# A change to a kernel

A Trainium2 kernel in raw Bass. Each change is traced through the code before it is run; then its result is given, and at the end why.

## The inputs

From the reference program:

~~~python
D_MODEL = 1024
BATCH = 1
SEQ = 1024
DEPTH = 1
DEC_BATCH = 8
DEC_SEQ = 8
PAST_LEN = 4096
PAGE_SIZE = 128
N_META = 16
MLA_HEADS = 8
MLA_Q_RANK = 256
MLA_KV_RANK = 128
MLA_NOPE = 64
MLA_ROPE = 32
MLA_V = 64
MLA_WIDTH = MLA_HEADS * MLA_V
MLA_SCALE = (MLA_NOPE + MLA_ROPE) ** -0.5
ROPE_THETA = 10000.0
Q_BLOCK = 128
HG_HEADS = 4
HG_DK = 128
HG_DV = 128
HG_WIDTH = HG_HEADS * HG_DV
HG_CHUNK = 64
N_EXPERTS = 64
TOP_K = 8
D_EXPERT = 256
D_SHARED = 256
ROUTED_SCALE = 2.5
MOE_BLOCK = 128
NORM_EPS = 1e-6
ALPHA = (2.0 * DEPTH) ** 0.25
BETA = (8.0 * DEPTH) ** -0.25
IN_SPLITS = (MLA_Q_RANK, MLA_KV_RANK, MLA_ROPE, HG_HEADS * HG_DK, HG_HEADS * HG_DK,
             HG_WIDTH, HG_WIDTH, D_MODEL, D_MODEL)
D_IN = MLA_Q_RANK + MLA_KV_RANK + MLA_ROPE + 2 * HG_HEADS * HG_DK + 2 * HG_WIDTH + 2 * D_MODEL
kernel_name = 'hybrid_mla_hgrn2_moe_step'
~~~

The reference program's inputs, by name, type and shape:

~~~text
x_prompt: float32 [1, 1024, 1024]
x_sample: float32 [8, 8, 1024]
cache_mla_ckv: float32 [1, 320, 128, 128]
cache_mla_krope: float32 [1, 320, 128, 32]
state_hgrn: float32 [1, 8, 4, 128, 128]
page_table: int32 [8, 32]
meta_tokens: float32 [16, 1024]
hg_lb_logits: float32 [2, 512]
w_in: float32 [1, 1024, 4512]
q_norm: float32 [1, 256]
kv_norm: float32 [1, 128]
w_uq: float32 [1, 256, 768]
w_uk: float32 [1, 128, 8, 64]
w_uv: float32 [1, 128, 8, 64]
hg_norm: float32 [1, 128]
w_br_mla: float32 [1, 512, 1024]
w_br_hg: float32 [1, 512, 1024]
w_out: float32 [1, 1024, 1024]
ln1_g: float32 [1, 1024]
ln1_b: float32 [1, 1024]
router_w: float32 [1, 1024, 64]
router_bias: float32 [1, 64]
w_exp_gate: float32 [1, 64, 1024, 256]
w_exp_up: float32 [1, 64, 1024, 256]
w_exp_down: float32 [1, 64, 256, 1024]
w_sh_gate: float32 [1, 1024, 256]
w_sh_up: float32 [1, 1024, 256]
w_sh_down: float32 [1, 256, 1024]
ln2_g: float32 [1, 1024]
ln2_b: float32 [1, 1024]
~~~

## The kernel

This version passes the check below. Parts that the changes do not touch are left out, as marked.

~~~python
import concourse.bass as bass
from concourse import mybir
from contextlib import ExitStack
import numpy as np
F32 = mybir.dt.float32
F32R = mybir.dt.float32r
BF16 = mybir.dt.bfloat16
I32 = mybir.dt.int32
ALU = mybir.AluOpType
ACT = mybir.ActivationFunctionType
AX = mybir.AxisListType
DM, SEQ, N_META, SAMPLES, NEW, PAST, PAGE = 1024, 1024, 16, 8, 8, 4096, 128
# ... lines 13 to 22 left out
T = TP + TS
NT = -(-T // 128)
# ... lines 25 to 27 left out
CH = T // NCH
KD = DM // 128
# ... lines 30 to 35 left out
C_GB = C_GA + DM
D_IN = C_GB + DM
# ... lines 38 to 42 left out
def rows(i):
    return 128 if i < NT - 1 else LAST
# ... lines 45 to 47 left out
    def take(self, *shape):
        n = int(np.prod(shape))
        v = self.tensor[:, self.at:self.at + n]
        self.at += n
        assert self.at <= self.words, (self.at, self.words)
        if len(shape) == 2:
            v = v.rearrange("p (a b) -> p a b", a=shape[0])
        if len(shape) == 3:
            v = v.rearrange("p (a b c) -> p a b c", a=shape[0], b=shape[1])
        if len(shape) == 4:
            v = v.rearrange("p (a b c d) -> p a b c d", a=shape[0], b=shape[1], c=shape[2])
        return v
class Steps:
    def __init__(self, eng, sem):
        self.eng, self.sem, self.n = eng, sem, 0
# ... lines 63 to 71 left out
def stage_latents(nc, S, I, O):
    arena, split, PS = S.arena, S.split, S.psum
    HI, LO = 0, 1
    QK, RING = KD // 4, 6
# ... lines 76 to 79 left out
    raw = S.early[:, 0:RING * QK * CH].rearrange("p (r n) -> p r n", r=RING)
    early = Arena(S.raw, RAW)
# ... lines 82 to 93 left out
    sem = S.sem
# ... lines 95 to 120 left out
    def quarter(q):
        return raw[:, q % RING].rearrange("p (k t) -> p k t", k=QK)
# ... lines 123 to 310 left out
    arena, PS, sem = S.arena, S.psum, S.sem
# ... lines 312 to 539 left out
def stage_sample_attention(nc, S, I, O):
    arena, PS, sem = S.arena, S.psum, S.sem
# ... lines 542 to 611 left out
    def _(sp):
# ... lines 613 to 619 left out
        S.inputs_in = [S.keep(f"h_r{q}") for q in range(3)]
        for q, src in enumerate((I["w_rows"][:, 0:KD * 128], I["x_tiles"][0], I["w_rows"][:, KD * 128:2 * KD * 128])):
            sp.dma_start(S.raw[:, KD * 128 * q:KD * 128 * (q + 1)], src).then_inc(S.inputs_in[q], 16)
# ... lines 623 to 893 left out
def stage_recurrence_inputs(nc, S, I, O):
    arena, split, PS, sem = S.arena, S.split, S.psum, S.sem
# ... lines 896 to 898 left out
    RING = 3
    x = [split.take(KD, T) for _ in (HI, LO)]
    w = split.take(4, 2, KD * 128)
    raw = S.raw.rearrange("p (r n) -> p r n", r=RING)
# ... lines 903 to 915 left out
    def loaded(piece):
        v = raw[:, number[piece] % RING]
# ... lines 918 to 923 left out
    def _(sp):
        for q, (kind, p) in enumerate(pieces):
# ... lines 926 to 937 left out
            sp.dma_start(raw[:, q % RING], src).then_inc(raw_in[q % RING], 16)
# ... lines 939 to 1056 left out
def stage_recurrence(nc, S, I, O):
    arena, PS, sem = S.arena, S.psum, S.sem
# ... lines 1059 to 1089 left out
    squared, ms_ready, rooted, rinv_ready, hg_ready, t_full, t_copied = (sem("r_" + x) for x in ("sq", "ms", "rt", "ri", "hg", "tf", "tc"))
    kz_ready, state_out = sem("r_kz"), S.keep("r_out")
    S.state_out, S.merge_in = state_out, [S.keep(f"m_r{j}") for j in range(3)]
# ... lines 1093 to 1100 left out
    def _(sp):
# ... lines 1102 to 1105 left out
        sp.dma_start(S.raw[:, 0:4 * 128], I["w_merge"][0][:, KD * 128:(KD + 4) * 128]).then_inc(S.merge_in[0], 16)
        sp.dma_start(S.raw[:, (KD + 4) * 128:(2 * KD + 4) * 128], I["w_merge"][0][:, 0:KD * 128]).then_inc(S.merge_in[1], 16)
# ... lines 1108 to 1137 left out
    def _(pe):
# ... lines 1139 to 1202 left out
        def turn_out(c, n=128):
# ... lines 1204 to 1208 left out
            ins.then_inc(t_full, 1)
# ... lines 1210 to 1260 left out
    def _(act):
# ... lines 1262 to 1286 left out
        def keep_out(c, n=128):
            act.wait_ge(t_full, c + 1)
# ... lines 1289 to 1462 left out
def stage_merge(nc, S, I, O):
    arena, split, PS, sem = S.arena, S.split, S.psum, S.sem
    HI, LO = 0, 1
    BR, RING, WR = 4, 3, 3
    J = 2 * KD
    GATE, WORDS = KD * 128, (KD + BR) * 128
# ... lines 1469 to 1472 left out
    raw = [S.raw[:, 0:WORDS], S.raw[:, WORDS:2 * WORDS], arena.take(1, WORDS)[:, 0]]
# ... lines 1474 to 1477 left out
    S.wout_in = sem("m_wout")
# ... lines 1479 to 1488 left out
    def loaded(piece):
        v = raw[number[piece] % RING]
# ... lines 1491 to 1506 left out
    def _(sp):
        for q, piece in enumerate(pieces):
# ... lines 1509 to 1520 left out
            if kind == "w" and a in (8, 12, 16, 20):
# ... lines 1522 to 1524 left out
                sp.dma_start(S.wout[:, k:k + 2].rearrange("p k n -> p (k n)"), I["w_out"][:, DM * k:DM * (k + 2)]).then_inc(S.wout_in, 16)
# ... lines 1526 to 1614 left out
            dve.wait_ge(rows_hi, 2 * n + e + 1)
            dve.tensor_tensor(b[:, e, LO], rows_of(n, e), b[:, e, HI].bitcast(F32), ALU.subtract).then_inc(rows_lo, 1)
        def unit(u):
            n, j = u // J, u % J
            out = S.merged[:, j // 2, CH * n:CH * (n + 1)]
            dve.wait_ge(sig_ready, u + 1)
            dve.wait_ge(branch_full, u + 1)
            if j % 2 == 0:
                dve.tensor_tensor(out, sg[:, u % 2], branch_bank(u), ALU.mult).then_inc(gated, 1)
                dve.wait_ge(gated, u + 1)
                dve.tensor_copy(sg[:, u % 2, 0:1], sg[:, u % 2, 0:1]).then_inc(unit_done, 1)
            else:
                dve.tensor_tensor(sg[:, u % 2], sg[:, u % 2], branch_bank(u), ALU.mult).then_inc(gated, 1)
                dve.wait_ge(gated, u + 1)
                dve.tensor_tensor(out, out, sg[:, u % 2], ALU.add).then_inc(unit_done, 1)
        part_rows(0, 0)
        part_piece("wb", 0)
        part_piece("wg", 0)
        part_piece("x", 0)
        part_piece("x", 1)
        part_rows(0, 1)
        part_piece("w", 1)
        for u in range(NCH * J):
            n, j = u // J, u % J
            if j < J - 2:
                unit(u)
                if u + 2 < NCH * J:
                    part_piece("w", u + 2)
            elif n + 1 < NCH:
                if j == J - 2:
                    part_piece("w", u + 2)
                else:
                    part_piece("x", 2 * n + 2)
                    part_piece("x", 2 * n + 3)
                    unit(u - 1)
                    part_rows(n + 1, 0)
                    unit(u)
                    part_rows(n + 1, 1)
                    part_piece("w", u + 2)
            else:
                unit(u)
    S.close(block)
def stage_route(nc, S, I, O):
    arena, PS, sem = S.arena, S.psum, S.sem
    mark = arena.at
    wout = S.wout
    x, gb = S.x_pair, S.gain_bias
    shared_in = sem("o_sh")
    wr = arena.take(KD, EXPERTS)
    bias, eoff, ones, pid = arena.take(EXPERTS), arena.take(EXPERTS), arena.take(MINIS // 2), arena.take(2)
    one = ones[:, 0:EXPERTS]
    stats, mv = arena.take(2, 12), arena.take(2, 4)
    score, biased, left, sel, rank, place = (arena.take(2, EXPERTS) for _ in range(6))
    top = arena.take(2, 8)
    sums = arena.take(2, 2)
    spill = arena.take(2 * TOPK, EXPERTS)
    slot = arena.take(2, TOPK)
    slot_i = arena.take(2, TOPK).bitcast(I32)
    entry = arena.take(2, TOPK, 2)
    token = arena.take(NT).bitcast(I32)
    sel_b = S.early[:, 4 * DM:4 * DM + NT * EXPERTS // 2].bitcast(BF16).rearrange("p (i e) -> p i e", i=NT)
    before, before_b = arena.take(128), arena.take(64).bitcast(BF16)
    ones_b = arena.take(64).bitcast(BF16)
    over = arena.take(2, EXPERTS)
    ob, row0, cols = arena.take(EXPERTS), arena.take(2, EXPERTS), arena.take(2, 8)
# ... lines 1680 to 1686 stand in the diff
    scattered = [scattered, sem("o_sc1")]
    own_s, count_full, cols_ready, tab_full = sem("o_own"), sem("o_cf"), sem("o_cr"), sem("o_tabf")
# ... lines 1689 to 1694 stand in the diff
    wd_in, full, gate_free = sem("d_wd"), sem("d_full"), sem("d_free")
    sig_ready, h_ready, row_full, y_ready = (sem("d_" + n) for n in ("sg", "hr", "rf", "yr"))
    xg_zero, quartered, X = sem("d_xz"), sem("d_qt"), S.X
    y_out = X.stored
    def bank3(g):
        return PS[:, 3 * (g % 2):3 * (g % 2) + NCH, 0:CH]
    def mixed(i):
        return S.merged[:, 0:KS, 128 * i:128 * i + rows(i)]
    def col3(v):
        return v.rearrange("p (n c) -> p n c", n=NCH)
    block = S.block()
    @block.sync
    def _(sp):
        sp.dma_start(wr.rearrange("p k n -> p (k n)"), I["router_w"]).then_inc(w_in, 16)
        for dst, name in ((gb[:, 0], "ln1_g"), (gb[:, 1], "ln1_b"), (bias, "router_bias"), (eoff, "c_eoff"), (pid[:, 0:1], "c_pid"),
                          (token, "c_token"), (before, "c_before"), (evens[0:1], "c_evens")):
            sp.dma_start(dst, I[name]).then_inc(c_in, 16)
        for i in range(NT):
            if i >= 2:
                sp.wait_ge(sum_ready, i - 1)
            sp.dma_start(x[0:rows(i), i % 2], I["x_rows"][128 * i:128 * i + rows(i)]).then_inc(x_in[i % 2], 16)
        sp.dma_start(S.w_shared.rearrange("p j k n -> p (j k n)"), I["w_shared"]).then_inc(shared_in, 16)
        for i in range(NT):
            if i == NT - 1:
# ... lines 1719 to 1727 stand in the diff
        for s in range(2):
            sp.wait_ge(scattered[s], 16 * TOPK * ((NT + 1 - s) // 2))
        sp.dma_start(words(X.ent_main), slots[0:MAIN]).then_inc(X.ent_in, 16)
        for q in range(4):
            sp.dma_start(words(X.ent_rest[REST * q:REST * (q + 1)]), slots[MAIN:CAP]).then_inc(X.ent_in, 16)
# ... lines 1733 to 1739 stand in the diff
            pool.wait_ge(entry_ready, i + 1)
            for k in range(TOPK):
                pool.indirect_dma_start(out=S.table, out_offset=bass.IndirectOffsetOnAxis(ap=slot_i[0:rows(i), i % 2, k:k + 1], axis=0),
# ... lines 1743 to 1749 stand in the diff
            pool.memset(X.xg_rest[:, n], 0.0).then_inc(xg_zero, 1)
        pool.wait_ge(X.ent_in, 16 * 5)
        pool.wait_ge(quartered, 4)
        pool.wait_ge(xg_zero, 4)
        for n in range(2):
            pool.tensor_copy(X.gi[:, n, 0:2].bitcast(I32), X.ent_main[:, n].bitcast(I32)).then_inc(X.gi_ready, 1)
            pool.tensor_copy(X.gi[:, n, 2:4].bitcast(I32), X.ent_rest[:, n].bitcast(I32)).then_inc(X.gi_ready, 1)
            pool.wait_ge(X.gi_ready, 2 * n + 2)
            for hf, (dst, src, last_row) in enumerate(((X.xg, S.x1_dram, T - 1), (X.xg_rest, X.x1_quarters, 4 * T - 1))):
                pool.indirect_dma_start(out=dst[:, n], out_offset=None, in_=src,
                                        in_offset=bass.IndirectOffsetOnAxis(ap=X.gi[:, n, 2 * hf:2 * hf + 1].bitcast(I32), axis=0),
                                        bounds_check=last_row, oob_is_err=False).then_inc(X.xg_in[n], 16)
            pool.tensor_copy(X.wi[:, n, 0:1], X.ent_main[:, n, 1:2]).then_inc(X.wi_ready[n], 1)
            pool.tensor_copy(X.wi[0:2 * REST, n, 1:2], X.ent_rest[0:2 * REST, n, 1:2]).then_inc(X.wi_ready[n], 1)
    @block.tensor
    def _(pe):
        def mix(i):
            r = rows(i)
            if i >= 2:
                pe.wait_ge(sum_ready, i - 1)
            for c in range(2):
                for k in range(KS, KD):
                    pe.matmul(PS[0:r, 2 * (i % 2) + c], S.merged[:, k, 128 * i:128 * i + r], wout[:, k, 512 * c:512 * (c + 1)],
                              start=(k == KS), stop=False)
            pe.wait_ge(m_parted, i + 1)
            for c in range(2):
                cut = slice(512 * c, 512 * (c + 1))
                for k in range(KS):
                    if i == 0 and c == 0:
                        pe.wait_ge(w_parted, k + 1)
                    hi, lo = m_hi[:, i % 2, k, 0:r], m_lo[:, i % 2, k, 0:r]
                    bank = PS[0:r, 2 * (i % 2) + c]
                    pe.matmul(bank, hi, w_hi[:, k, cut], start=False, stop=False)
                    pe.matmul(bank, hi, w_lo[:, k, cut], start=False, stop=False)
                    ins = pe.matmul(bank, lo, w_hi[:, k, cut], start=False, stop=(k == KS - 1))
            ins.then_inc(mix_full, 1)
        def turn(i):
            r = rows(i)
            pe.wait_ge(x1_ready, i + 1)
            for g in range(2):
                if i:
                    pe.wait_ge(t_copied[g], i)
                for k in range(4):
                    ins = pe.transpose(PS[:, 4 + g, 128 * k:128 * k + r], S.x1[i][0:r, 512 * g + 128 * k:512 * g + 128 * (k + 1)], S.ident[0:r, 0:r])
                ins.then_inc(t_full, 1)
        def route(i):
            r = rows(i)
            pe.wait_ge(t_copied[0], i + 1)
            pe.wait_ge(t_copied[1], i + 1)
            if i:
                pe.wait_ge(score_ready, i)
            for k in range(KD):
                ins = pe.matmul(PS[0:r, 6, 0:EXPERTS], S.xT[:, k, 128 * i:128 * i + r], wr[:, k], start=(k == 0), stop=(k == KD - 1))
            ins.then_inc(logit_full, 1)
        def places(i):
            r = rows(i)
            pe.wait_ge(sel_ready, i + 1)
            if i:
                pe.wait_ge(entry_ready, i)
            for j in range(i):
                pe.matmul(PS[0:r, 7, 0:EXPERTS], ones_b[:, 0:r], sel_b[:, j], start=(j == 0), stop=False)
            pe.matmul(PS[0:r, 7, 0:EXPERTS], before_b[0:r, 0:r], sel_b[0:r, i], start=(i == 0), stop=True).then_inc(place_full, 1)
        def shared(g, n):
            f, j = g // 2, g % 2
# ... lines 1814 to 1853 left out
        ins.then_inc(tab_full, 1)
        pe.wait_ge(h_ready, 1)
        for n in range(NCH):
            shared(3, n)
        pe.wait_ge(wd_in, 16)
        pe.wait_ge(h_ready, 2)
        for i in range(NT):
            r = rows(i)
            if i >= 4:
                pe.wait_ge(y_ready, i - 3)
            for c in range(2):
                for f in range(2):
                    ins = pe.matmul(PS[0:r, 2 * (i % 4) + c], hT[:, f, 128 * i:128 * i + r], wd[:, f, 512 * c:512 * (c + 1)],
                                    start=(f == 0), stop=(f == 1))
            ins.then_inc(row_full, 1)
    def copy_back(eng, g, i, copy):
        eng.wait_ge(t_full, 2 * i + g + 1)
        copy(S.xT[:, 4 * g:4 * g + 4, 128 * i:128 * i + rows(i)],
             PS[:, 4 + g].rearrange("p (k t) -> p k t", k=4)[:, :, 0:rows(i)]).then_inc(t_copied[g], 1)
    @block.scalar
    def _(act):
        def round_rows(i):
            if i >= 2:
                act.wait_ge(mix_full, i - 1)
            act.copy(m_hi[:, i % 2, :, 0:rows(i)], mixed(i)).then_inc(m_rounded, 1)
        act.wait_ge(S.wout_in, 64)
        for k in range(KS):
            act.copy(w_hi[:, k], wout[:, k]).then_inc(w_rounded, 1)
        round_rows(0)
        for i in range(NT + 1):
            if i + 1 < NT:
                round_rows(i + 1)
            if i:
                copy_back(act, 0, i - 1, act.copy)
            if i < NT:
                r = rows(i)
                act.wait_ge(var_ready, i + 1)
                act.activation(mv[0:r, i % 2, 1:2], mv[0:r, i % 2, 1:2], ACT.Sqrt).then_inc(rooted, 1)
            if i:
                r = rows(i - 1)
                act.wait_ge(logit_full, i)
                if i > 2:
                    act.wait_ge(entry_ready, i - 2)
                act.activation(score[0:r, (i - 1) % 2], PS[0:r, 6, 0:EXPERTS], ACT.Sigmoid).then_inc(score_ready, 1)
        for f in range(2):
            act.wait_ge(full, 2 * f + 1)
            if f:
                act.wait_ge(h_ready, 1)
            act.activation(col3(sg), bank3(0), ACT.Sigmoid).then_inc(sig_ready, 1)
    @block.vector
    def _(dve):
        own = Steps(dve, own_s)
        def part_rows(i):
            dve.wait_ge(m_rounded, i + 1)
            dve.tensor_tensor(m_lo[:, i % 2, :, 0:rows(i)], mixed(i), m_hi[:, i % 2, :, 0:rows(i)].bitcast(F32), ALU.subtract).then_inc(m_parted, 1)
        for k in range(KS):
            dve.wait_ge(w_rounded, k + 1)
            dve.tensor_tensor(w_lo[:, k], wout[:, k], w_hi[:, k].bitcast(F32), ALU.subtract).then_inc(w_parted, 1)
        part_rows(0)
        dve.wait_ge(c_in, 16 * 8)
        dve.tensor_copy(before_b, before).then_inc(bf_ready, 1)
        dve.memset(ones_b, 1.0).then_inc(bf_ready, 1)
        own.link(dve.memset(ones, 1.0))
        def norm(i):
            r, s = rows(i), i % 2
# ... lines 1919 to 1924 stand in the diff
            own.did(dve.bn_stats(stats[0:r, s, 0:6], y[:, 0:512]))
            own.link(dve.bn_stats(stats[0:r, s, 6:12], y[:, 512:1024]))
            own.link(dve.bn_aggr(mv[0:r, s, 0:2], stats[0:r, s]))
            dve.tensor_scalar(mv[0:r, s, 1:2], mv[0:r, s, 1:2], EPS, None, ALU.add).then_inc(var_ready, 1)
            dve.wait_ge(rooted, i + 1)
            own.link(dve.reciprocal(mv[0:r, s, 2:3], mv[0:r, s, 1:2]))
            own.link(dve.tensor_scalar(y, y, mv[0:r, s, 0:1], mv[0:r, s, 2:3], ALU.subtract, ALU.mult))
            own.link(dve.tensor_tensor(y, y, gb[0:r, 0], ALU.mult))
            dve.tensor_tensor(y, y, gb[0:r, 1], ALU.add).then_inc(x1_ready, 1)
        def choose(i):
            r, s = rows(i), i % 2
            dve.wait_ge(score_ready, i + 1)
            if i >= 2:
                dve.wait_ge(scattered[s], 16 * TOPK * (i // 2))
            own.link(dve.tensor_tensor(biased[0:r, s], score[0:r, s], bias[0:r], ALU.add))
            own.link(dve.max(top[0:r, s], biased[0:r, s]))
            own.link(dve.match_replace(left[0:r, s], top[0:r, s], biased[0:r, s], -3e38))
            own.link(dve.tensor_tensor(sel[0:r, s], left[0:r, s], biased[0:r, s], ALU.not_equal))
            dve.tensor_copy(sel_b[0:r, i], sel[0:r, s]).then_inc(sel_ready, 1)
            own.did(dve.tensor_tensor_scan(rank[0:r, s], one[0:r], sel[0:r, s], 0.0, ALU.mult, ALU.add))
            own.link(dve.scalar_tensor_tensor(left[0:r, s], score[0:r, s], 1.0, sel[0:r, s], ALU.mult, ALU.mult, accum_out=sums[0:r, s, 0:1]))
            own.did(dve.tensor_tensor(rank[0:r, s], rank[0:r, s], sel[0:r, s], ALU.mult))
            own.link(dve.reciprocal(sums[0:r, s, 1:2], sums[0:r, s, 0:1]))
            own.link(dve.tensor_scalar(left[0:r, s], left[0:r, s], sums[0:r, s, 1:2], ROUTED_SCALE, ALU.mult, ALU.mult))
        def enter(i):
            r, s = rows(i), i % 2
            dve.wait_ge(place_full, i + 1)
            own.link(dve.scalar_tensor_tensor(place[0:r, s], PS[0:r, 7, 0:EXPERTS], float(EXPERTS), eoff[0:r], ALU.mult, ALU.add))
            own.settle()
            for k in range(TOPK):
                own.did(dve.scalar_tensor_tensor(spill[0:r, k], rank[0:r, s], float(k + 1), place[0:r, s], ALU.is_equal, ALU.mult,
                                                 accum_out=slot[0:r, s, k:k + 1]))
                own.did(dve.scalar_tensor_tensor(spill[0:r, TOPK + k], rank[0:r, s], float(k + 1), left[0:r, s], ALU.is_equal, ALU.mult,
                                                 accum_out=entry[0:r, s, k, 1:2]))
            own.did(dve.tensor_copy(entry[0:r, s, :, 0].bitcast(I32), token[0:r, i:i + 1].to_broadcast([r, TOPK])))
            own.settle()
            dve.tensor_copy(slot_i[0:r, s], slot[0:r, s]).then_inc(entry_ready, 1)
        def shared_gate(f):
            dve.wait_ge(sig_ready, f + 1)
            dve.tensor_tensor(col3(sg), col3(sg), bank3(0), ALU.mult).then_inc(gate_free, 1)
        def shared_hidden(f):
            dve.wait_ge(gate_free, f + 1)
            dve.wait_ge(full, 2 * f + 2)
            dve.tensor_tensor(col3(hT[:, f]), col3(sg), bank3(1), ALU.mult).then_inc(h_ready, 1)
        for i in range(NT + 2):
            if i == NT + 1:
                shared_gate(0)
                shared_hidden(0)
            if i + 1 < NT:
                part_rows(i + 1)
            if 1 <= i <= NT:
                copy_back(dve, 1, i - 1, dve.tensor_copy)
            if i < NT:
                norm(i)
            if i >= 2:
                enter(i - 2)
            if 1 <= i <= NT:
                choose(i - 1)
        dve.wait_ge(count_full, 1)
        own.link(dve.tensor_scalar(over[:, 0], PS[:, 6, 0:EXPERTS], float(CAP), None, ALU.is_gt))
        for k in range(1, LAYERS):
            own.link(dve.scalar_tensor_tensor(over[:, k % 2], PS[:, 6, 0:EXPERTS], float(CAP + REST * k), over[:, (k - 1) % 2], ALU.is_gt, ALU.add))
        n_over = over[:, (LAYERS - 1) % 2]
        own.did(dve.tensor_scalar(pid[:, 1:2], pid[:, 0:1], 128.0, None, ALU.add))
        own.link(dve.tensor_tensor_scan(ob, one, n_over, 0.0, ALU.mult, ALU.add))
        for z in range(2):
            m = pid[:, z:z + 1]
            own.did(dve.scalar_tensor_tensor(row0[:, 0], ob, m, one, ALU.is_le, ALU.mult, accum_out=cols[:, z, 0:1]))
            own.link(dve.scalar_tensor_tensor(row0[:, 1], ob, m, n_over, ALU.is_le, ALU.mult, accum_out=cols[:, z, 1:2]))
            own.did(dve.tensor_scalar(mini_cols[:, z:z + 1], cols[:, z, 0:1], float(EXPERTS - 1), None, ALU.min))
            own.did(dve.tensor_scalar(cols[:, z, 2:3], cols[:, z, 0:1], EXPERTS - 0.5, 1000.0, ALU.is_gt, ALU.mult))
            own.link(dve.tensor_tensor(cols[:, z, 3:4], m, cols[:, z, 1:2], ALU.subtract))
            own.link(dve.tensor_tensor(cols[:, z, 3:4], cols[:, z, 3:4], cols[:, z, 2:3], ALU.add))
            ins = dve.tensor_scalar(mini_cols[:, 2 + z:3 + z], cols[:, z, 3:4], float(LAYERS), None, ALU.min)
            if z == 0:
                own.link(ins)
        ins.then_inc(cols_ready, 1)
        own.link(dve.scalar_tensor_tensor(pair_row[0:1], evens[0:1], ob[0:1, EXPERTS - 1:EXPERTS], ones[0:1], ALU.is_lt, ALU.mult,
                                          accum_out=cols[0:1, 0, 7:8]))
        own.link(dve.tensor_scalar(cols[0:1, 0, 7:8], cols[0:1, 0, 7:8], 2.0, None, ALU.max))
        own.did(dve.tensor_copy(S.pairs_i[0:1, 0:1], cols[0:1, 0, 7:8]))
        shared_gate(1)
        dve.wait_ge(tab_full, 1)
        own.link(dve.tensor_copy(X.blocks_i[0:1].rearrange("p a m -> p (a m)"), PS[0:1, 7, 0:2 * MINIS]))
        shared_hidden(1)
        def quarters():
            dve.wait_ge(X.ent_in, 16 * 5)
            for q in range(4):
                v = X.ent_rest[REST * q:REST * (q + 1), :, 0].bitcast(I32)
                dve.tensor_scalar(v, v, 4.0, float(q), ALU.mult, ALU.add).then_inc(quartered, 1)
        for i in range(NT):
            r = rows(i)
            if i == 2:
                quarters()
# ... lines 2019 to 2024 stand in the diff
    arena.at = mark
class ExpertBuffers:
    def __init__(self, S, mla, hq, mix):
        def blocks(v, n):
            return [v[:, 2 * DM * j:2 * DM * (j + 1)] for j in range(n)]
        T2, FREE = 3 * T, KD * T
        entries = 2 * EXPERTS
        g0, u0 = blocks(mla, 2)
        g1, u1 = blocks(mix[:, T2:], 2)
        d1 = mix[:, 0:2 * DM]
        self.small = Arena(mix[:, 2 * DM:T2], T2 - 2 * DM)
        at = T2 + 4 * DM
        self.ent_main = mix[:, at:at + entries].rearrange("p (n w) -> p n w", w=2)
        self.picks = Arena(mix[:, at + entries:FREE], FREE - at - entries)
        self.y = mix[:, FREE:FREE + 2 * DM].rearrange("p (s n) -> p s n", s=2)
        self.y_rest = mix[:, FREE + 2 * DM:FREE + 2 * DM + DM // 2].rearrange("p (s n) -> p s n", s=2)
        at = FREE + 5 * DM
        d0 = mix[:, at:at + 2 * DM]
        self.ent_rest = mix[:, at + 2 * DM:at + 2 * DM + entries].rearrange("p (n w) -> p n w", w=2)
        self.x_rest = self.small.take(2, 4, REST)
        self.raw = [[g0, u0, d0], [g1, u1, d1]]
        self.xg = hq[:, 0:2 * DM].rearrange("p (s n) -> p s n", s=2)
        self.xg_rest = hq[:, 2 * DM:2 * DM + DM // 2].rearrange("p (s n) -> p s n", s=2)
        self.gi, self.wi, self.si = self.picks.take(2, 4), self.picks.take(2, 2), self.picks.take(2, 4)
        self.ent_mini, self.mini = self.picks.take(2, 2), self.picks.take(2, 2)
        self.blocks_i = self.picks.take(2, MINIS).bitcast(I32)
        self.raw_in = [[S.keep(f"e_{n}{s}") for s in range(2)] for n in ("wg", "wu", "wd")]
        self.xg_in, self.wi_ready = ([S.keep(f"e_{n}{s}") for s in range(2)] for n in ("xg", "wi"))
        self.ent_in, self.gi_ready = S.keep("e_en"), S.keep("e_gi")
        self.x1_quarters = S.x1_dram.rearrange("t (q c) -> (t q) c", q=4)
        self.y_quarters = S.y_dram.rearrange("t (q c) -> (t q) c", q=4)
        self.stored = [S.keep(f"d_yo{j}") for j in range(3)]
def stage_experts(nc, S, I, O):
    split, PS, sem, X = S.split, S.psum, S.sem, S.X
    raw, xg, xg_rest, y, y_rest, x_rest, ent_main, ent_rest, gi, wi, si = X.raw, X.xg, X.xg_rest, X.y, X.y_rest, X.x_rest, X.ent_main, X.ent_rest, X.gi, X.wi, X.si
    sg, h = X.small.take(DEXP), X.small.take(DEXP)
    sg_rest, up_rest, h_rest = (X.small.take(128) for _ in range(3))
    hT_rest = X.small.take(2, REST)
    spare = X.picks.take(8)
    wr = split.take(2, 2, 2, 2 * DM)
    wdr = split.take(2, 2 * DM)
    xr = split.take(2, KD, MAIN)
    hr = split.take(2, 2, MAIN)
    raw_in, xg_in, wi_ready, gi_ready = X.raw_in, X.xg_in, X.wi_ready, X.gi_ready
    y_out, y_free = ([sem(f"e_{n}{s}") for s in range(2)] for n in ("yo", "yf"))
    si_ready, passed = sem("e_si"), sem("e_ps")
    rounded, parted = ([sem(f"e_{n}{j}") for j in range(3)] for n in ("hi", "lo"))
    xr_full, xr_rounded, xr_parted = sem("e_xrf"), sem("e_xrh"), [sem("e_xrl0"), sem("e_xrl1")]
    main_full, rest_full, sig_ready, gated, h_made = (sem("e_" + n) for n in ("gm", "gr", "sg", "gg", "hm"))
    hT_full, hr_rounded, hr_parted = sem("e_ht"), sem("e_hrh"), sem("e_hrl")
    part_full, part_copied = sem("e_pf"), sem("e_pc")
    xrest_full, xrest_copied = sem("e_xef"), sem("e_xec")
    XBANK, MBANK, RBANK, DBANK, EBANK, HBANK = (0, 1), 2, 3, (4, 5), 6, 7
    HI, LO = 0, 1
    GATE, UP, DOWN = 0, 1, 2
    PRODUCTS = ((HI, HI), (HI, LO), (LO, HI))
    LASTP = EXPERTS // 2 - 1
    ent_mini, picked = X.ent_mini, X.mini
    mini_in, mini_x = [sem("e_mi0"), sem("e_mi1")], [sem("e_mx0"), sem("e_mx1")]
    mini_out = [sem("e_mo0"), sem("e_mo1")]
    mini_index, mini_full, mini_copied = (sem("e_m" + n) for n in ("q", "f", "c"))
    mini_free = [sem("e_mr0"), sem("e_mr1")]
    def mini_pairs(eng):
        return eng.value_load(S.pairs_i[0:1, 0:1], min_val=2, max_val=MINIS // 2)
# ... lines 2089 to 2102 left out
    def _(sp):
        def weights(s, j, e):
            name = ("w_exp_gate", "w_exp_up", "w_exp_down")[j]
            src = I[name][bass.ds(e, 1)].rearrange("a p n -> p (a n)")
            sp.dma_start(raw[s][j], src).then_inc(raw_in[j][s], 16)
# ... lines 2108 to 2152 left out
    def _(pool):
# ... lines 2154 to 2158 left out
        def gather(s, turn, at):
            n = 2 * turn + s
            pick(gi, s, at, gi_ready, 2 * n + 2)
            for hf, (dst, src, last_row) in enumerate(((xg, S.x1_dram, T - 1), (xg_rest, X.x1_quarters, 4 * T - 1))):
# ... lines 2163 to 2236 left out
    def _(pe):
# ... lines 2238 to 2253 left out
        def rest_products(s):
            for k in range(KD):
                for w in (GATE, UP):
                    for f in range(2):
                        q, at = REST * (2 * w + f), DEXP * k + 128 * f
                        ins = pe.matmul(PS[q:q + REST, RBANK, 0:128], x_rest[:, k % 2, k // 2], raw[s][w][:, at:at + 128],
# ... lines 2260 to 2286 left out
        def down(s, turn_, c):
# ... lines 2288 to 2292 left out
            for f in range(2):
                at = DM * f + 512 * c
# ... lines 2295 to 2298 left out
        def down_rest_products(s):
            for f in range(2):
                for q in range(4):
                    at = DM * f + 256 * q
                    ins = pe.matmul(PS[REST * q:REST * (q + 1), EBANK, 0:256], hT_rest[:, f], raw[s][DOWN][:, at:at + 256],
# ... lines 2304 to 2361 left out
    def _(act):
        def round_weights(s, turn_, j):
            act.wait_ge(raw_in[j][s], 16 * (turn_ + 1))
            act.copy(parts(s, j)[:, HI], raw[s][j]).then_inc(rounded[j], 1)
# ... lines 2366 to 2437 left out
    def _(dve):
        def part_weights(s, turn_, j):
            dve.wait_ge(rounded[j], 2 * turn_ + s + 1)
            dve.tensor_tensor(parts(s, j)[:, LO], raw[s][j], parts(s, j)[:, HI].bitcast(F32), ALU.subtract).then_inc(parted[j], 1)
# ... lines 2442 to 2528 left out
def stage_out(nc, S, I, O):
    arena, PS, sem = S.arena, S.psum, S.sem
    mark = arena.at
    y = arena.take(NT, DM)
    gb = arena.take(2, DM)
# ... lines 2534 to 2577 left out
    def _(dve):
        own = Steps(dve, own_s)
        def moments(i):
            r = rows(i)
            dve.wait_ge(y_in[i], 16)
            own.did(dve.bn_stats(stats[0:r, i, 0:6], y[0:r, i, 0:512]))
            own.link(dve.bn_stats(stats[0:r, i, 6:12], y[0:r, i, 512:1024]))
            own.link(dve.bn_aggr(mv[0:r, i, 0:2], stats[0:r, i]))
            dve.tensor_scalar(mv[0:r, i, 1:2], mv[0:r, i, 1:2], EPS, None, ALU.add).then_inc(var_ready, 1)
        def gain(i):
            r = rows(i)
            dve.wait_ge(normed, i + 1)
            dve.tensor_tensor(y[0:r, i], y[0:r, i], gb[0:r, 0], ALU.mult).then_inc(scaled, 1)
        moments(0)
        for i in range(NT):
            r = rows(i)
            if i + 1 < NT:
                moments(i + 1)
            dve.wait_ge(rooted, i + 1)
            own.link(dve.reciprocal(mv[0:r, i, 2:3], mv[0:r, i, 1:2]))
            dve.tensor_scalar(mv[0:r, i, 3:4], mv[0:r, i, 0:1], mv[0:r, i, 2:3], -1.0, ALU.mult, ALU.mult).then_inc(shift_ready, 1)
            if i == 0:
                dve.wait_ge(gb_in, 32)
            else:
                gain(i - 1)
        gain(NT - 1)
        r = rows(NT - 1)
        dve.wait_ge(scaled, NT)
        dve.tensor_tensor(y[0:r, NT - 1], y[0:r, NT - 1], gb[0:r, 1], ALU.add).then_inc(last_done, 1)
    S.close(block)
    arena.at = mark
class State:
    def __init__(self, nc, ctx):
        self.nc, self.ctx = nc, ctx
        self.base = Arena(ctx.enter_context(nc.sbuf_tensor("base", [128, BASE], F32)), BASE)
        self.psum = ctx.enter_context(nc.psum_tensor("banks", [128, 8, 512], F32))
        self.parts, self.free = [], ARENA
        ctx.callback(self.shut, 0)
        self.sems = []
    def sem(self, name):
        self.sems.append(self.nc.alloc_semaphore(name))
        return self.sems[-1]
    def keep(self, name):
        return self.nc.alloc_semaphore(name)
    def space(self, name, words=None, kind=F32):
        words = self.free if words is None else words
        self.free -= words
        part = ExitStack()
        arena = Arena(part.enter_context(self.nc.sbuf_tensor(name, [128, words], kind)), words)
        self.parts.append((part, words))
        return arena
    def shut(self, n):
        while len(self.parts) > n:
            part, words = self.parts.pop()
            part.close()
            self.free += words
    def recycle(self):
        self.nc.clear_and_free_semaphores(self.sems)
        self.nc.all_engine_barrier()
        self.sems = []
    def block(self):
        self.open = self.nc.Block()
        return self.open.__enter__()
    def close(self, block):
        self.open.__exit__(None, None, None)
# ... lines 2643 to 2649 stand in the diff
        S = State(nc, ctx)
        S.ident = S.base.take(128)
        S.ident_b = S.base.take(64).bitcast(BF16)
        S.pairs_i = S.base.take(2).bitcast(I32)
        mla = S.space("mla", 4 * T).tensor
        S.mlaT = mla[:, :].rearrange("p (a t) -> p a t", a=4)
        S.early = mla[:, :]
        S.raw = S.space("raw", RAW).tensor[:, :]
        a = S.space("keys", HEADS * VDIM + 2 * T + NT * CKV + 10 * 128)
        S.wuv = a.take(HEADS * VDIM)
        S.ckvT, S.krT = a.take(T), a.take(T)
        S.ckv_rows = a.take(NT, CKV)
        S.qs_c, S.qs_r = a.take(4, 128), a.take(4, 128)
        S.qt_c, S.qt_r = a.take(128), a.take(128)
        a = S.space("queries", HEADS * (T + LAST + NOPE) + NT * ROPE)
        S.qh = a.take(HEADS, T)
        S.qlat = a.take(HEADS, LAST)
        S.wuk = a.take(HEADS * NOPE)
        S.kr_rows = a.take(NT, ROPE)
        S.split = S.space("latents_split", 4 * KD * CH + 6 * KD * 128 + 4 * KD * ROPE, F32R)
        S.arena = S.space("latents_rest")
        stage_latents(nc, S, I, O)
        S.shut(4)
        S.arena = S.space("prompt")
        stage_prompt_attention(nc, S, I, O)
        S.shut(3)
        S.arena = S.space("sample")
        stage_sample_attention(nc, S, I, O)
        S.recycle()
        S.shut(2)
        hq = S.space("hq", HGH * T).tensor
        S.hq = hq[:, :].rearrange("p (h t) -> p h t", h=HGH)
        hg = S.space("hg", HGH * T + NT * 1024 + 512)
        S.hf = hg.take(HGH, T)
        S.hrows = hg.take(NT, 1024)
        S.gain_b = hg.take(512)
        S.split = S.space("inputs_split", 2 * KD * T + 8 * KD * 128, F32R)
        S.arena = S.space("inputs_rest")
        stage_recurrence_inputs(nc, S, I, O)
        S.shut(4)
        S.arena = S.space("recurrence")
        stage_recurrence(nc, S, I, O)
        S.shut(3)
        S.table = nc.dram_tensor("slot_table", [SLOTS, 2], I32).ap()
        S.x1_dram = nc.dram_tensor("x1_rows", [T, DM], F32).ap()
        S.y_dram = nc.dram_tensor("y_rows", [T, DM], F32).ap()
        mix = S.space("mix", KD * T + KD * DM)
        S.merged = mix.take(KD, T)
        S.wout = mix.take(KD, DM)
        S.split = S.space("merge_split", 2 * KD * CH + 16 * CH + 6 * (KD + 4) * 128, F32R)
        S.arena = S.space("merge_rest")
        stage_merge(nc, S, I, O)
        S.shut(4)
# ... lines 2703 to 2710 stand in the diff
        stage_route(nc, S, I, O)
        S.recycle()
        S.shut(4)
        S.split = S.space("split", SPLIT, F32R)
        stage_experts(nc, S, I, O)
        S.shut(0)
        S.arena = S.space("out")
        stage_out(nc, S, I, O)
def constants():
    half = ROPE // 2
    pos = np.concatenate([np.arange(TP), PAST + np.arange(TS) % NEW]).astype(np.float32)
    inv = (np.float32(10000.0) ** (-np.arange(half, dtype=np.float32) / np.float32(half))).astype(np.float32)
    ang = (inv[:, None] * pos[None, :]).astype(np.float32)
    cos, sin = np.cos(ang).astype(np.float32), np.sin(ang).astype(np.float32)
    k = np.arange(128)
    causal = np.where(k[None, :] <= k[:, None], 0.0, NEG).astype(np.float32)
    e, t = np.arange(128) // 64, np.arange(128) % NEW
    smask = np.full((128, 4, LAST), NEG, np.float32)
    for p in range(4):
        for r in range(128):
            c = TAIL + NEW * (2 * p + e[r])
            smask[r, p, c:c + t[r] + 1] = 0.0
    tmask = np.where(np.arange(TAIL)[None] <= (k % TAIL)[:, None], 0.0, NEG).astype(np.float32)
    r, c = k[:, None], k[None, :]
    r, c = r % 32, c[:, 0:32]
    levels = [((r >> l + 1) == (c >> l + 1)) & ((r >> l) % 2 == 0) & ((c >> l) % 2 == 1) for l in range(5)]
    levels = np.stack([np.tile(m, (1, HGH)) for m in levels], 1).astype(np.uint8).reshape(128, -1).view(np.int32)
    rowblock = np.where(np.arange(LAST) < TAIL, 0, 1 + (np.arange(LAST) - TAIL) // NEW)
    blocks = (rowblock[:, None] == np.arange(1 + SAMPLES)[None, :]).astype(np.float32)
    table = np.zeros((SLOTS, 2), np.int32)
    table[:, 0] = T + np.arange(SLOTS) % CAP
    token = (128 * np.arange(NT)[None, :] + k[:, None]).astype(np.int32)
    f = np.float32
    return {"c_table": table, "c_token": token, "c_pid": k[:, None].astype(f),
            "c_before": (k[:, None] < k[None, :]).astype(f), "c_evens": (2 * np.arange(MINIS // 2))[None].astype(f),
            "c_eoff": np.broadcast_to(np.arange(EXPERTS).astype(f), (128, EXPERTS)),
            "c_causal": causal, "c_smask": smask.reshape(128, -1), "c_tmask": tmask,
            "c_levels": levels, "c_blocks": blocks, "c_eye4": np.tile(np.eye(32, dtype=np.float32), (4, HGH)),
            "c_eighth": np.broadcast_to((k % 8)[:, None], (128, 2 * SAMPLES)).astype(np.int32),
            "c_ident": np.eye(128, dtype=np.float32),
            "c_cos": np.tile(np.concatenate([cos, cos]), (4, 1)),
            "c_sin": np.tile(np.concatenate([-sin, sin]), (4, 1))}
OUTS = [(1, SEQ, DM), (SAMPLES, NEW, DM), (1, 1, TP, CKV), (1, 1, TP, ROPE), (1, 1, HGH, HGD, HGD),
        (1, SAMPLES, NEW, CKV), (1, SAMPLES, NEW, ROPE), (1, SAMPLES, HGH, HGD, HGD)]
def kernel(**inputs):
    import concourse.bacc as bacc
    from concourse.bass_utils import run_bass_kernel_spmd as run
    nc = bacc.Bacc("TRN2", target_bir_lowering=False, num_devices=1)
    arrays, I = {}, {}
    pt = inputs["page_table"]
    for name in ("ln1_g", "ln1_b", "ln2_g", "ln2_b", "router_bias"):
        inputs[name] = np.broadcast_to(inputs[name], (128, inputs[name].shape[1]))
    for name in ("w_exp_gate", "w_exp_up", "w_exp_down"):
        w = inputs[name][0]
        inputs[name] = w.reshape(EXPERTS, -1, 128, w.shape[2]).transpose(0, 2, 1, 3).reshape(EXPERTS, 128, 2 * DM)
    kr = inputs["cache_mla_krope"]
    inputs["cache_mla_krope"] = kr.reshape(-1, 8, 4, 4, ROPE).transpose(0, 1, 3, 2, 4).reshape(kr.shape)
    def slabs(w):
        return w.reshape(-1, 128, w.shape[1]).transpose(1, 0, 2)
    def flat(*parts):
        return np.concatenate([p.reshape(128, -1) for p in parts], 1)
    x = np.concatenate([inputs.pop("meta_tokens"), inputs.pop("x_prompt")[0], inputs.pop("x_sample").reshape(TS, DM)], 0)
    inputs["x_rows"] = x
    inputs["x_tiles"] = np.pad(x, ((0, 128 * NT - T), (0, 0))).reshape(NT, 128, KD, 128).transpose(0, 3, 2, 1).reshape(NT, 128, KD * 128)
    inputs["x_cols"] = x.T.reshape(KD, 128, NCH, CH).transpose(2, 1, 0, 3)
# ... lines 2776 to 2783 left out
    inputs["w_merge"] = np.stack([flat(slabs(w[:, C_GA + c:C_GA + c + 128]), slabs(bra[:, c:c + 128]),
                                       slabs(w[:, C_GB + c:C_GB + c + 128]), slabs(brb[:, c:c + 128])) for c in range(0, DM, 128)])
# ... lines 2786 to 2789 left out
    for name in ("w_sh_down", "w_out", "router_w"):
# ... lines 2791 to 2796 left out
        I[name] = nc.dram_tensor(f"in_{name}", a.shape, mybir.dt.from_np(a.dtype), kind="ExternalInput").ap()
# ... lines 2798 to 2801 left out
~~~

## The check

Each version is built for the chip and then run in the instruction-level simulator with its race detector on. The run must end, and the outputs must be finite and agree with the reference within bounds. A version can fail by a data race, a semaphore race, a deadlock, NaN or inf, wrong values, a read of memory that it has not written, or a refusal by the build. The simulator fills memory that was never written with NaN and refuses most reads of bytes that still belong to an earlier tile.

## Change 1, to the kernel above

~~~diff
--- before.py
+++ after.py
@@ -1680,7 +1680,7 @@
     mini_cols = arena.take(4)
     evens, pair_row = arena.take(MINIS // 2), arena.take(MINIS // 2)
     w_in, c_in, bf_ready = sem("o_w"), sem("o_c"), sem("o_bf")
-    x_in, x1_out = [sem("o_x0"), sem("o_x1")], sem("o_out")
+    x_in, x1_out = [sem("o_x0"), sem("o_x1")], [sem(f"o_out{j}") for j in range(3)]
     mix_full, sum_ready, var_ready, rooted, x1_ready = sem("o_mix"), sem("o_sum"), sem("o_var"), sem("o_root"), sem("o_x1r")
     t_full, t_copied = sem("o_tf"), [sem("o_tc0"), sem("o_tc1")]
     logit_full, score_ready, sel_ready, place_full, entry_ready, scattered = (sem("o_" + n) for n in ("lf", "sr", "sl", "pf", "er", "sc"))
@@ -1689,6 +1689,7 @@
     KS = MIX_SPLIT
     w_hi, w_lo = S.split.take(KS, DM), S.split.take(KS, DM)
     m_hi, m_lo = S.split.take(2, KS, 128), S.split.take(2, KS, 128)
+    again = [sem(f"o_ag{j}") for j in range(3)]
     w_rounded, w_parted, m_rounded, m_parted = sem("o_whi"), sem("o_wlo"), sem("o_mhi"), sem("o_mlo")
     wd, y = wout[:, 0:2], wout[:, 2:5]
     hT, sg = S.merged[:, 0:2], S.merged[:, 2]
@@ -1719,9 +1720,16 @@
                 sp.wait_ge(mix_full, NT)
                 sp.dma_start(wd.rearrange("p k n -> p (k n)"), I["w_sh_down"]).then_inc(wd_in, 16)
             sp.wait_ge(x1_ready, i + 1)
-            sp.dma_start(S.x1_dram[128 * i:128 * i + rows(i)], S.x1[i][0:rows(i)]).then_inc(x1_out, 16)
+            sp.dma_start(S.x1_dram[128 * i:128 * i + rows(i)], S.x1[i][0:rows(i)]).then_inc(x1_out[i % 3], 16)
         for n, j, name in ((0, 0, "w_exp_gate"), (0, 1, "w_exp_up"), (1, 0, "w_exp_gate"), (1, 1, "w_exp_up"), (0, 2, "w_exp_down")):
             sp.dma_start(X.raw[n][j], I[name][n]).then_inc(X.raw_in[j][n], 16)
+        def reload(i):
+            sp.dma_start(S.x1[i][0:rows(i)], S.x1_dram[128 * i:128 * i + rows(i)]).then_inc(again[i % 3], 16)
+        sp.wait_ge(t_full, 2 * NT)
+        for j in range(3):
+            sp.wait_ge(x1_out[j], 16 * 3)
+        for i in range(3):
+            reload(i)
         slots = S.table.rearrange("(r e) w -> r (e w)", e=EXPERTS)
         def words(v):
             return v.rearrange("p e w -> p (e w)").bitcast(I32)
@@ -1733,7 +1741,8 @@
         for i in range(NT):
             sp.wait_ge(y_ready, i + 1)
             sp.dma_start(S.y_dram[128 * i:128 * i + rows(i)], y[0:rows(i), i % 3]).then_inc(y_out[i % 3], 16)
-        sp.wait_ge(x1_out, 16 * NT)
+            if i + 3 < NT:
+                reload(i + 3)
     @block.gpsimd
     def _(pool):
         for i in range(NT):
@@ -1743,7 +1752,8 @@
                                         in_=entry[0:rows(i), i % 2, k].bitcast(I32), in_offset=None).then_inc(scattered[i % 2], 16)
         pool.wait_ge(scattered[0], 16 * TOPK * ((NT + 1) // 2))
         pool.wait_ge(scattered[1], 16 * TOPK * (NT // 2))
-        pool.wait_ge(x1_out, 16 * NT)
+        for j in range(3):
+            pool.wait_ge(x1_out[j], 16 * 3)
         pool.wait_ge(full, 4)
         for n in range(2):
             pool.memset(X.xg[:, n], 0.0).then_inc(xg_zero, 1)
@@ -1919,6 +1929,9 @@
             y = S.x1[i][0:r]
             dve.wait_ge(mix_full, i + 1)
             dve.wait_ge(x_in[s], 16 * (i // 2 + 1))
+            if i >= 3:
+                dve.wait_ge(t_full, 2 * (i - 2))
+                dve.wait_ge(x1_out[i % 3], 16 * (i // 3))
             dve.scalar_tensor_tensor(y, x[0:r, s], ALPHA, PS[0:r, 2 * s:2 * s + 2].rearrange("p b c -> p (b c)"),
                                      ALU.mult, ALU.add).then_inc(sum_ready, 1)
             dve.wait_ge(sum_ready, i + 1)
@@ -2019,6 +2032,7 @@
             dve.wait_ge(row_full, i + 1)
             if i >= 3:
                 dve.wait_ge(y_out[i % 3], 16 * (i // 3))
+            dve.wait_ge(again[i % 3], 16 * (i // 3 + 1))
             dve.scalar_tensor_tensor(y[0:r, i % 3], S.x1[i][0:r], ALPHA, PS[0:r, 2 * (i % 4):2 * (i % 4) + 2].rearrange("p b c -> p (b c)"),
                                      ALU.mult, ALU.add).then_inc(y_ready, 1)
     S.close(block)
@@ -2643,7 +2657,7 @@
 BASE = 128 + 64 + 8
 ARENA = 53200 - BASE
 RAW = 3 * KD * 128
-MIX_SPLIT = 2
+MIX_SPLIT = 4
 SPLIT = 5 * 2 * 2 * DM + 2 * KD * MAIN + 4 * MAIN
 def build(nc, I, O):
     with ExitStack() as ctx:
@@ -2703,8 +2717,7 @@
         S.split = S.space("mix_split", MIX_SPLIT * (2 * DM + 4 * 128), F32R)
         a = S.arena = S.space("route")
         S.xT = a.take(KD, T)
-        x1 = a.take(NT - 3, DM)
-        S.x1 = [S.raw[:, DM * i:DM * (i + 1)] if i < 3 else x1[:, i - 3] for i in range(NT)]
+        S.x1 = [S.raw[:, DM * (i % 3):DM * (i % 3 + 1)] for i in range(NT)]
         S.x_pair, S.gain_bias = (mla[:, 2 * DM * j:2 * DM * (j + 1)].rearrange("p (a n) -> p a n", a=2) for j in range(2))
         S.w_shared = hq[:, 0:2 * KD * DEXP].rearrange("p (j k n) -> p j k n", j=2, k=KD)
         S.X = ExpertBuffers(S, mla, hq, mix.tensor)
~~~

### Trace

1. The diff, hunk by hunk.
   - `x1_out` becomes three semaphores, `o_out0..2`.
   - `again`, three semaphores, is new.
   - SP: the store of `S.x1[i]` increments `x1_out[i % 3]`. `reload(i)` copies `x1_dram` back into `S.x1[i]` and increments `again[i % 3]`. Reloads 0..2 follow waits on `t_full` and `x1_out`; reloads 3..8 follow the y stores. The tail wait on `x1_out` goes.
   - Pool: one wait becomes three, each for 48.
   - DVE `norm`: for `i >= 3`, waits on `t_full` and `x1_out[i % 3]`.
   - DVE final sum: a wait on `again[i % 3]`.
   - `MIX_SPLIT` goes from 2 to 4.
   - `S.x1` becomes a ring of three 1024-word slots in `S.raw`; the arena tile `x1` goes.

2. Sizes. The reference gives 1024 + 16 prompt rows and 64 sample rows, so T = 1104, NT = 9, and `rows(8)` is 80. `RAW = 3 * KD * 128` is 3072 words, exactly three slots of DM. `mix_split` grows from 2 * 2560 = 5120 words to 4 * 2560 = 10240, while the route arena loses (9 - 3) * 1024 = 6144 words. The net is 1024 words fewer, so space does not stop the build.

3. The split at KS = 4. The four takes need 2 * 4 * 1024 + 2 * (2 * 4 * 128) = 10240 words, which is the allocation. `mix` runs the plain products over k = 4..7 with `start=(k == KS)`, and the split products over k = 0..3 with stop at k = 3. ACT rounds four slabs and DVE parts four, and PE waits on `w_parted` for `k + 1` up to 4. Each bank gets one start and one stop. This closes.

4. Is a ring slot overwritten in `norm` before its readers finish? Row tile i reuses the slot of i - 3. `turn(j)` adds two to `t_full`, so `t_full >= 2 * (i - 2)` means turn(i - 3) is done: 2 for i = 3, 8 for i = 6, 12 for i = 8. The wait `x1_out[i % 3] >= 16 * (i // 3)` gives 16 on semaphore 0 for i = 3, 32 on semaphore 0 for i = 6, and 32 on semaphore 2 for i = 8, each covering the store of i - 3. The next store on one semaphore can only follow the next norm of that slot, so increments of two stores do not mix. As a guard on the data, both waits are right.

5. Can the `t_full` wait be met where it stands? Before `norm(3)`, DVE runs `copy_back(dve, 1, 2, ...)`, which waits for `t_full >= 2 * 2 + 1 + 1` = 6. The new wait asks for only 2. It adds nothing that could block.

6. Can the `x1_out` wait be met where it stands? The store it needs is on SP, so the SP stream decides. After the constants, SP runs its first loop, which the diff leaves alone:
   `for i in range(NT):` / `if i >= 2:` / `sp.wait_ge(sum_ready, i - 1)` / `sp.dma_start(x[0:rows(i), i % 2], ...)`.
   Only after all nine x loads and the `w_shared` load does the second loop start, holding `sp.wait_ge(x1_ready, i + 1)` and the store with `x1_out[i % 3]`. Both loops are in the one `_(sp)` body, so the sequencer reaches store 0 after x load 8.

7. The first loop by hand. Loads 0 and 1 issue at once. Load 2 needs `sum_ready >= 1` (norm 0), load 3 needs 2 (norm 1), and load 4 needs 3 (norm 2). Load 5 needs `sum_ready >= 4`, which is the increment of the sum in `norm(3)`. Load 8 would need 7, the sum of `norm(6)`.

8. The DVE side. `sum_ready` is incremented by `dve.scalar_tensor_tensor(y, x[0:r, s], ...)` inside `norm`, once per row tile. Norms 0, 1 and 2 skip the new waits and bring it to 3. `norm(3)` passes `mix_full >= 4` if PE keeps pace, and `x_in[1] >= 32` through load 3. It then passes `t_full >= 2` and stands at `dve.wait_ge(x1_out[0], 16)`, before its sum. So `sum_ready` stays at 3.

9. Does another instruction release either side? `x1_out[0]` is a fresh semaphore whose increments come from the stores of tiles 0, 3 and 6, all in SP's second loop. Reloads increment `again`, not `x1_out`. SP sits at `sum_ready >= 4`, two loops' worth of code before store 0. Part of the PE body is left out, but its printed uses of `sum_ready` are waits, and the counts in step 7 match one increment per norm: PE `mix(i)` waits `i - 1` before reusing banks of i - 2. The Pool, waiting for all three `x1_out` at 48, gives no store either. The cycle is closed: SP load 5 waits for norm 3's sum, norm 3 waits for store 0, and store 0 is queued behind load 5 on SP.

10. Was that order harmless before? Formerly each row tile had its own `S.x1[i]`, so `norm` never waited on a store, and stores could come after all loads. The new wait is what reverses that dependency. Timing cannot rescue it, since the SP wait precedes the store in program order.

11. The rest, briefly. Reloads 0..2 would follow `t_full >= 18` and 48 on each `x1_out`, so all nine stores would have landed before the slots were rewritten and the DRAM rows read. Reload i + 3 follows `y_ready >= i + 1`, after the sum has read that slot. The DVE wait `again[i % 3] >= 16 * (i // 3 + 1)` gives 16, 32, 48 and covers the right reload. The removed tail wait on `x1_out` is covered by the earlier SP waits. None of these lines is reached.

12. Forecast. The cycle in step 9 is certain on every schedule and occurs at row tile 3, before any reload or any Pool read of `x1_dram`. The build has room for the tiles, and the splits are consistent. The run should stop with SP on `sum_ready >= 4` and DVE on `o_out0 >= 16`, a deadlock.

Verdict before the run: it deadlocks (chance of passing: 2 in 100).

### Result

The version deadlocked.

~~~text
DeadlockException: Deadlock detected!
simulate(): machine quiescent with 16 timeline(s) still parked — deadlock:
  core 0 I-11662: parked on SemWait { wait: SyncWait { sync_type: semaphore, id: 186, ant_name: Some("o_sum"), wait_mode: sem_ge_imm, wait_value: Some(4), wait_reg: None }, receive_overhead_ns: 0 }
  core 0 I-11762: parked on SemWait { wait: SyncWait { sync_type: semaphore, id: 197, ant_name: Some("o_er"), wait_mode: sem_ge_imm, wait_value: Some(2), wait_reg: None }, receive_overhead_ns: 8 }
  core 0 I-12242: parked on SemWait { wait: SyncWait { sync_type: semaphore, id: 189, ant_name: Some("o_x1r"), wait_mode: sem_ge_imm, wait_value: Some(4), wait_reg: None }, receive_overhead_ns: 12 }
  core 0 I-12755: parked on SemWait { wait: SyncWait { sync_type: semaphore, id: 187, ant_name: Some("o_var"), wait_mode: sem_ge_imm, wait_value: Some(4), wait_reg: None }, receive_overhead_ns: 8 }
  core 0 I-12960: parked on SemWait { wait: SyncWait { sync_type: semaphore, id: 182, ant_name: Some("o_out0"), wait_mode: sem_ge_imm, wait_value: Some(16), wait_reg: None }, receive_overhead_ns: 7 }
[cut]
~~~

## Trying a fix

Step 9 names this cycle: `o_sum` at 4 is SP before x load 5, and `o_out0` at 16 is DVE in `norm(3)`. Stores must join the load loop. A lag of three suffices: `sum_ready >= i - 1` already puts `norm(i - 3)` behind. The message is cut.

~~~diff
--- before.py
+++ after.py
@@ -1711,15 +1711,19 @@
                           (token, "c_token"), (before, "c_before"), (evens[0:1], "c_evens")):
             sp.dma_start(dst, I[name]).then_inc(c_in, 16)
+        def store(i):
+            sp.wait_ge(x1_ready, i + 1)
+            sp.dma_start(S.x1_dram[128 * i:128 * i + rows(i)], S.x1[i][0:rows(i)]).then_inc(x1_out[i % 3], 16)
         for i in range(NT):
             if i >= 2:
                 sp.wait_ge(sum_ready, i - 1)
             sp.dma_start(x[0:rows(i), i % 2], I["x_rows"][128 * i:128 * i + rows(i)]).then_inc(x_in[i % 2], 16)
+            if i >= 3:
+                store(i - 3)
         sp.dma_start(S.w_shared.rearrange("p j k n -> p (j k n)"), I["w_shared"]).then_inc(shared_in, 16)
-        for i in range(NT):
+        for i in range(NT - 3, NT):
             if i == NT - 1:
                 sp.wait_ge(mix_full, NT)
                 sp.dma_start(wd.rearrange("p k n -> p (k n)"), I["w_sh_down"]).then_inc(wd_in, 16)
-            sp.wait_ge(x1_ready, i + 1)
-            sp.dma_start(S.x1_dram[128 * i:128 * i + rows(i)], S.x1[i][0:rows(i)]).then_inc(x1_out[i % 3], 16)
+            store(i)
         for n, j, name in ((0, 0, "w_exp_gate"), (0, 1, "w_exp_up"), (1, 0, "w_exp_gate"), (1, 1, "w_exp_up"), (0, 2, "w_exp_down")):
             sp.dma_start(X.raw[n][j], I[name][n]).then_inc(X.raw_in[j][n], 16)
~~~

Store 0 now follows x load 3, ahead of SP's wait for `sum_ready >= 4`. Stores 0 to 5 issue in the load loop and 6 to 8 after it, so each `x1_out` still reaches 48. No space or semaphore is added. The remaining risk is a fault in the reloads or the wider split, which the deadlock kept from running; their printed waits appear sufficient. Chance of passing: 86 in 100.

The patched version passed the check.

The patched version passed: the cycle is cured with the ring, its guards and the reloads kept. The pass does not test a hunk alone, and the patched version was not run on a chip. "Stores must join the load loop" is too strong: a store issued from another queue could also escape the loads. The try also says that the deadlock kept the wider split from running, which holds only for the reloads: DVE passed `mix_full >= 4` before it stopped on `o_out0`, so the split products of row tiles 0 to 3 had run, with their results not yet checked. The patch gives up nothing of the change; `sum_ready >= i - 1` already implies each added `x1_ready` wait.

## Why change 1 failed

The rule comes from the code: `_(sp)` is one in-order program, so a store written after a loop of loads cannot release a wait on which one of those loads depends.

In the first kernel the same order was harmless: each row tile had its own `S.x1[i]`, and `norm` waited on no store.

A chip would be harmed too (not run): the waits are real semaphore waits, and the Trainium skill's page "Debugging Trainium Hangs" names unsatisfiable waits as a usual cause of hangs.

The trace in hindsight. The forecast was right. Steps 6 to 9 decided it.

Step 9 has two false phrases. "The Pool, waiting for all three `x1_out` at 48": Pool stops earlier, at `entry_ready` >= 2, as the `o_er` line shows. "Two loops' worth of code before store 0": what remains is loads 5 to 8 of one loop, the `w_shared` load and the `x1_ready` wait. Neither alters the cycle.

Step 9 also touched the omitted part of the PE body; the deadlock itself settles that nothing there releases the two waits.

To carry over. When separate buffers become a ring and a producer gains a wait on the store of the old contents, check where that store stands in the issuing engine's program, and whether an earlier wait there needs that same producer.
